# A change to a kernel

A Trainium2 kernel in raw Bass for eight cores. Each change is traced through the code before it is run; then its result is given, and at the end why.

## The inputs

From the reference program:

~~~python
D_MODEL = 1024
BATCH = 8
SEQ = 2048
DEPTH = 1
CHUNK = 64
D_RNN = D_MODEL // 2
RNN_BLOCKS = 8
RNN_BLOCK_W = D_RNN // RNN_BLOCKS
RNN_CONV_W = 4
RG_C = 8.0
ATT_HEAD_DIM = 64
D_ATT = D_MODEL // 2
N_ATT_HEADS = D_ATT // ATT_HEAD_DIM
LOOKBACK = 8
BAND = (LOOKBACK + 1) * CHUNK
REL_CLIP = 128
D_MIX = D_RNN + D_ATT
D_IN = 2 * D_RNN + 3 * D_ATT
D_FF = 2816
FFN_CONV_W = 3
EPS = 1e-6
ADA_SCALE = 0.5
NEG_INF = -1e30
kernel_name = "hybrid_rglru_chunkattn_convffn_adaln"
def setup_inputs(seed: int = 0) -> dict:
    key = jax.random.key(seed)
    ks = jax.random.split(key, 24)
    f32 = jnp.float32
    nrm = lambda k, shape, s: jax.random.normal(k, shape, f32) * s
    u = jax.random.uniform(ks[12], (DEPTH, D_RNN), f32, 0.9, 0.999)
    return {
        "x": nrm(ks[0], (BATCH, SEQ, D_MODEL), 1.0),
        "c": nrm(ks[1], (BATCH, D_MODEL), 1.0),
        "ada_w": nrm(ks[2], (DEPTH, D_MODEL, 6 * D_MODEL), ADA_SCALE * D_MODEL ** -0.5),
        "ada_b": nrm(ks[3], (DEPTH, 6 * D_MODEL), 0.02),
        "norm1_g": 1.0 + nrm(ks[4], (DEPTH, D_MODEL), 0.02),
        "w_in": nrm(ks[5], (DEPTH, D_MODEL, D_IN), D_MODEL ** -0.5),
        "rnn_conv_w": nrm(ks[6], (DEPTH, RNN_CONV_W, D_RNN), RNN_CONV_W ** -0.5),
        "rnn_conv_b": nrm(ks[7], (DEPTH, D_RNN), 0.02),
        "rg_wa": nrm(ks[8], (DEPTH, RNN_BLOCKS, RNN_BLOCK_W, RNN_BLOCK_W), RNN_BLOCK_W ** -0.5),
        "rg_ba": nrm(ks[9], (DEPTH, D_RNN), 0.02),
        "rg_wx": nrm(ks[10], (DEPTH, RNN_BLOCKS, RNN_BLOCK_W, RNN_BLOCK_W), RNN_BLOCK_W ** -0.5),
        "rg_bx": nrm(ks[11], (DEPTH, D_RNN), 0.02),
        "rg_lambda": jnp.log(u) - jnp.log1p(-u),
        "rel_bias": nrm(ks[13], (DEPTH, N_ATT_HEADS, 2 * REL_CLIP + 1), 0.5),
        "w_out": nrm(ks[14], (DEPTH, D_MIX, D_MODEL), D_MIX ** -0.5),
        "norm2_g": 1.0 + nrm(ks[15], (DEPTH, D_MODEL), 0.02),
        "w_up": nrm(ks[16], (DEPTH, D_MODEL, 2 * D_FF), D_MODEL ** -0.5),
        "ffn_conv_w": nrm(ks[17], (DEPTH, FFN_CONV_W, 2 * D_FF), FFN_CONV_W ** -0.5),
        "ffn_conv_b": nrm(ks[18], (DEPTH, 2 * D_FF), 0.02),
        "w_down": nrm(ks[19], (DEPTH, D_FF, D_MODEL), D_FF ** -0.5),
        "final_g": 1.0 + nrm(ks[20], (D_MODEL,), 0.02),
    }
~~~

## The kernel

This version passes the check below. Parts that the changes do not touch are left out, as marked.

~~~python
import contextlib
import numpy as np
import concourse.bass as bass
import concourse.mybir as mybir
from concourse.bass_utils import run_bass_kernel_spmd
F32 = mybir.dt.float32
BF16 = mybir.dt.bfloat16
ALU = mybir.AluOpType
AF = mybir.ActivationFunctionType
S = 2048
D = 1024
NCORE = 8
# ... lines 13 to 20 stand in the diff
TR = {0: (0, 1), 1: (0, 3), 2: (0, 5), 3: (0, 7), 4: (0, 7), 5: (2, 7), 6: (4, 7), 7: (6, 7)}
INP = [(p, mc, t) for p in (0, 1) for t in range(4) for mc in range(4)]
# ... lines 23 to 58 left out
ATT = att_steps()
N_ATT = len(ATT)
def build_program():
    nc = bass.Bass("TRN2", target_bir_lowering=False)
    def din(name, shape):
        return nc.dram_tensor(name, list(shape), F32, kind="ExternalInput").ap()
    xT = din("xT", [D, S])
# ... lines 66 to 76 left out
    rba = din("rba", [128, 4])
    rbx = din("rbx", [128, 4])
    rlam = din("rlam", [128, 4])
# ... lines 80 to 95 stand in the diff
        if at is None:
            at = off[0]
            off[0] += (nbytes + 31) // 32 * 32
            assert off[0] <= SB_END, (name, off[0])
        return nc.alloc_sbuf_tensor_at(name, list(shape), dt, offset=at)
    prm = alloc("prm", [128, 576], F32)
    pc = [0]
    def pslot(n):
        pc[0] += n
        assert pc[0] <= 576
        return prm[:, pc[0] - n:pc[0]]
    p_c, p_adab, p_mod = pslot(8), pslot(48), pslot(48)
    p_n1g, p_n2g, p_nfg = pslot(8), pslot(8), pslot(8)
# ... lines 109 to 119 stand in the diff
    Etab = alloc("Etab", [128, 8, 640], BF16)
    STAGE0 = off[0]
    xfull = alloc("xfull", [128, 8, 2048], F32)
    xrp = alloc("xrp", [128, 4, 2056], BF16, at=STAGE0)
    gg = alloc("gg", [128, 4, 2048], BF16, at=STAGE0 + 16448)
# ... lines 125 to 132 stand in the diff
    t_acc = alloc("t_acc", [128, 1024], F32)
    t_xcb = [alloc("t_xcb%d" % i, [128, 1024], BF16) for i in range(2)]
    t_A = [alloc("t_A%d" % i, [128, 1024], F32) for i in range(2)]
    t_B = [alloc("t_B%d" % i, [128, 1024], F32) for i in range(2)]
    t_C = [alloc("t_C%d" % i, [128, 1024], F32) for i in range(2)]
    rstd = alloc("rstd", [128, 2048], F32, at=TMP0)
    sqb = [alloc("sqb%d" % i, [128, 2048], BF16, at=TMP0 + 8192 + 4096 * i) for i in range(2)]
    wring = [alloc("wring%d" % i, [128, 8, 512], BF16) for i in range(3)]
# ... lines 141 to 162 stand in the diff
        return psum[:, i * 512 + c0:i * 512 + c0 + n]
    def banks2(i):
        return psum[:, i * 512:i * 512 + 1024]
    stack = contextlib.ExitStack()
    def sem(name):
        return stack.enter_context(nc.semaphore("s_" + name))
    prm_in, wg_in, tab_in = sem("prm_in"), sem("wg_in"), sem("tab_in")
# ... lines 170 to 193 stand in the diff
    def w_slot(kind, i):
        n = piece_no[kind, i]
        return n % 3, 16 * (n // 3 + 1)
    def w_free(pe_side, n):
        kind, i = NP[n - 3]
# ... lines 199 to 202 left out
    def sp_program(h):
# ... lines 204 to 206 left out
        for kc in range(8):
            h.dma_start(out=xfull[:, kc, :], in_=xT[kc * 128:(kc + 1) * 128, :]).then_inc(x_in[kc], 16)
# ... lines 209 to 242 stand in the diff
            while issued[0] < min(upto, len(NP)):
                n = issued[0]
                if n >= 3:
                    w_free(h, n)
                kind, i = NP[n]
                h.dma_start(out=wring[n % 3][:], in_=piece_src[kind][:, :, i * 512:(i + 1) * 512]).then_inc(w_in_s[n % 3], 16)
# ... lines 249 to 263 left out
        for what, j, k in MIX:
# ... lines 265 to 272 left out
            elif what == "R" and k in (8, 9):
# ... lines 274 to 279 left out
                h.tensor_tensor(g, g, t_B[hf][:], ALU.mult).then_inc(yr, 1)
            elif what == "M" and j + 2 < 12:
# ... lines 282 to 332 stand in the diff
                h.wait_ge(mod_v, i)
            for jj in range(4):
                j = i * 4 + jj
                for kc in range(8):
                    ins = h.matmul(bank(3, 1, j), slot[:, kc, jj * 128:(jj + 1) * 128], c_bf[:, kc:kc + 1], start=kc == 0, stop=kc == 7)
            ins.then_inc(mod_mm, 1)
        for kc in range(8):
            h.wait_ge(sq1, kc + 1)
            for t in range(4):
                ins = h.matmul(bank(4 + t), ones_bf[:], sqb[kc % 2][:, t * 512:(t + 1) * 512], start=kc == 0, stop=kc == 7)
            ins.then_inc(n1_mm, 1)
            if kc % 2 == 1:
# ... lines 345 to 347 left out
                slot, at = w_slot("ada", i)
# ... lines 349 to 369 left out
        for what, j, k in MIX:
# ... lines 371 to 408 left out
        def values(k):
# ... lines 410 to 416 left out
            for e in range(2):
                pr = slice(e * 64, (e + 1) * 64)
                hh = 2 * c + e
                h.matmul(psum[pr, ob * 512 + c0:ob * 512 + c0 + nco], vt[:, g["gkb"], hh * 64:(hh + 1) * 64], pbuf[k % 4][:, e, 0:nco],
                         start=g["first"], stop=g["last"])
            for e in range(2):
                pr = slice(e * 64, (e + 1) * 64)
                ins = h.matmul(psum[pr, db * 512 + c0:db * 512 + c0 + nco], ones_bf[:, 0:64], pbuf[k % 4][:, e, 0:nco],
                               start=g["first"], stop=g["last"])
            ins.then_inc(pv_mm, 1)
        for k in range(N_ATT + LAG):
            if k < N_ATT:
                scores(k)
            if k >= LAG:
# ... lines 431 to 527 stand in the diff
        h.activation(p_cl, p_lam, AF.Exp, scale=-1.0).then_inc(a_pre, 1)
        h.wait_ge(a_pre, 2)
        h.activation(p_cl, p_cl, AF.Ln, bias=1.0).then_inc(a_pre, 1)
        for kc in range(8):
# ... lines 532 to 534 left out
            h.activation(sqb[kc % 2][:], xfull[:, kc, :], AF.Square).then_inc(sq1, 1)
# ... lines 536 to 539 left out
        for hf in range(2):
# ... lines 541 to 566 left out
        for what, j, k in MIX:
            if what == "I":
                in_evict(j)
            elif what == "R" and k in (0, 3):
                hf = k // 3
                c = 2 * j + hf
                c0 = 8 + hf * 1024
# ... lines 574 to 580 stand in the diff
                             scale=p_cw[:, j * 4 + 3:j * 4 + 4]).then_inc(cv_a, 1)
            elif what == "R" and k in (1, 4):
# ... lines 583 to 594 left out
                h.activation(t_A[hf][:], t_A[hf][:], AF.Exp, bias=p_cl[:, j:j + 1], scale=p_cl[:, j:j + 1]).then_inc(rg_a, 1)
            elif what == "R" and k == 6:
                for hf in range(2):
                    h.wait_ge(a2, 2 * j + hf + 1)
                    h.activation(t_B[hf][:], t_B[hf][:], AF.Sqrt, bias=0.25, scale=-0.25).then_inc(rg_sq, 1)
        for k in range(N_ATT):
            nco, sb = ATT[k]["nco"], 4 * (k % 2)
            h.wait_ge(qk_mm, k + 1)
# ... lines 603 to 693 stand in the diff
        h.wait_ge(c_rdy, 1)
        h.tensor_scalar(c_bf[:], p_tmp, 0.5, None, ALU.mult).then_inc(c_rdy, 1)
        h.wait_ge(a_pre, 3)
        h.tensor_scalar(p_cl, p_cl, -4.0, None, ALU.mult).then_inc(gate_rdy, 1)
        h.tensor_scalar(p_ba, p_ba, 0.5, None, ALU.mult).then_inc(gate_rdy, 1)
        h.tensor_scalar(p_bx, p_bx, 0.5, None, ALU.mult).then_inc(gate_rdy, 1)
# ... lines 700 to 708 left out
        for hf in range(2):
# ... lines 710 to 715 left out
        def in_evict(n):
# ... lines 717 to 721 left out
            if p == 0:
                h.tensor_copy(xrp[:, mc, 8 + t * 512:8 + (t + 1) * 512], bank(n % 3)).then_inc(in_v, 1)
            elif p == 2:
                h.tensor_scalar(qs[:, mc, cs], bank(n % 3), 0.125, None, ALU.mult).then_inc(in_v, 1)
            elif p == 3:
                h.tensor_copy(ks[:, mc, cs], bank(n % 3)).then_inc(in_v, 1)
            else:
# ... lines 729 to 742 stand in the diff
                mod_add(j)
            elif k in (0, 3):
                hf = k // 3
                c = 2 * j + hf
# ... lines 747 to 753 stand in the diff
                for kk in range(3):
# ... lines 755 to 757 left out
                    if kk < 2:
                        if kk == 1:
                            h.wait_ge(cv_v, 2 * c + 1)
                        h.scalar_tensor_tensor(t_acc[:], src, wk, t_acc[:], ALU.mult, ALU.add).then_inc(cv_v, 1)
# ... lines 762 to 770 left out
            elif k in (7, 8):
# ... lines 772 to 775 left out
                h.tensor_tensor(t_C[hf][:], t_C[hf][:], t_B[hf][:], ALU.mult).then_inc(rb, 1)
# ... lines 777 to 779 left out
                if hf == 1:
# ... lines 781 to 786 stand in the diff
                u, c, qt = g["u"], g["c"], g["qt"]
                ob, db = (2, 3) if u % 2 == 0 else (6, 7)
                h.wait_ge(pv_mm, k + 1)
                if u >= 1:
                    h.wait_ge(ya, u)
                h.reciprocal(rden[:], bank(db)).then_inc(rd, 1)
                h.wait_ge(rd, u + 1)
# ... lines 794 to 874 stand in the diff
        block.gpsimd(pool_program)
# ... lines 876 to 888 left out
def prep_shared(ada_w, ada_b, norm1_g, w_in, rnn_conv_w, rnn_conv_b, rg_wa, rg_ba, rg_wx, rg_bx,
                rg_lambda, rel_bias, w_out, norm2_g, w_up, ffn_conv_w, ffn_conv_b, w_down, final_g):
    f = np.float32
    sh = {}
# ... lines 893 to 914 left out
    col = np.arange(640)[None, :]
    idx = np.clip(col - kk, -128, 128) + 128
# ... lines 917 to 927 stand in the diff
           rg_lambda, rel_bias, w_out, norm2_g, w_up, ffn_conv_w, ffn_conv_b, w_down, final_g):
    x = np.asarray(x)
# ... lines 930 to 942 left out
~~~

## The check

Each version is built for the chip and then run in the instruction-level simulator with its race detector on. The run must end, and the outputs must be finite and agree with the reference within bounds. A version can fail by a data race, a semaphore race, a deadlock, NaN or inf, wrong values, a read of memory that it has not written, or a refusal by the build. The simulator fills memory that was never written with NaN and refuses most reads of bytes that still belong to an earlier tile.

## Change 1, to the kernel above

~~~diff
--- before.py
+++ after.py
@@ -13,8 +13,7 @@
 DFF = 2816
 NFC = DFF // 128
 EPS = 1e-6
-NU = 5
-ND = 2
+NU = 4
 B0 = 16512
 SB_END = 229344
 LAG = 3
@@ -80,16 +79,15 @@
     tbias = din("tbias", [8, 128, 640])
     ident = din("ident", [128, 128])
     w_out = din("w_out", [D, D])
-    w_up = din("w_up", [D, 2 * DFF])
+    wup = din("wup", [NFC, 128, 2048])
     fcw = din("fcw", [128, 44 * 3])
     fcb = din("fcb", [128, 44])
-    w_down = din("w_down", [DFF, D])
+    wdn = din("wdn", [8, 128, NFC * 128])
+    x2d = nc.dram_tensor("x2d", [D, S], F32, kind="Internal").ap()
     outT = nc.dram_tensor("outT", [D, S], F32, kind="ExternalOutput").ap()
     ada_v = ada_w.rearrange("(kc p) n -> p kc n", p=128)
     win_v = w_in.rearrange("(kc p) n -> p kc n", p=128)
     wout_v = w_out.rearrange("(kc p) n -> p kc n", p=128)
-    wup_v = w_up.rearrange("(kc p) n -> p kc n", p=128)
-    wdn_v = w_down.rearrange("(kc p) n -> p kc n", p=128)
     off = [B0]
     def alloc(name, shape, dt, at=None):
         nbytes = int(np.prod(shape[1:])) * (4 if dt == F32 else 2)
@@ -109,11 +107,11 @@
     p_gm1, p_gm2 = pslot(8), pslot(8)
     p_cw, p_cb, p_ba, p_bx, p_lam, p_cl = pslot(16), pslot(4), pslot(4), pslot(4), pslot(4), pslot(4)
     p_tmp, p_fcw, p_fcb = pslot(8), pslot(132), pslot(44)
-    p_hz, p_halo = pslot(8), pslot(176)
     sh1, sc1, g1m = p_mod[:, 0:8], p_mod[:, 8:16], p_mod[:, 16:24]
     sh2, sc2, g2m = p_mod[:, 24:32], p_mod[:, 32:40], p_mod[:, 40:48]
+    ones_bf = alloc("ones_bf", [128, 128], BF16)
+    LOW0 = off[0]
     c_bf = alloc("c_bf", [128, 8], BF16)
-    ones_bf = alloc("ones_bf", [128, 128], BF16)
     ident_bf = alloc("ident_bf", [128, 128], BF16)
     wabd = alloc("wabd", [128, 512], BF16)
     wxbd = alloc("wxbd", [128, 512], BF16)
@@ -125,8 +123,6 @@
     qs = alloc("qs", [128, 4, 2048], BF16, at=STAGE0 + 16448 + 16384)
     ks = alloc("ks", [128, 4, 2048], BF16, at=STAGE0 + 16448 + 32768)
     off[0] = STAGE0 + 16448 + 49152
-    DL0 = STAGE0 + 16448 + 16384
-    delta1 = alloc("delta1", [128, 8, 2048], BF16, at=DL0)
     hy = alloc("hy", [128, 8, 2048], BF16)
     vt = alloc("vt", [128, 16, 512], BF16)
     TMP0 = off[0]
@@ -141,22 +137,23 @@
     pbuf = [alloc("pbuf%d" % i, [128, 2, 512], BF16) for i in range(4)]
     rden = alloc("rden", [128, 512], F32, at=TMP0)
     aring = [alloc("aring%d" % i, [128, 8, 512], BF16) for i in range(2)]
-    off[0] = STAGE0
-    h2b = [alloc("h2h%d" % i, [128, 8, 1024], BF16) for i in range(2)]
-    assert off[0] <= DL0
-    HY0 = DL0 + 32768
-    off[0] = HY0
-    sq2 = [alloc("sq2_%d" % i, [128, 1024], BF16) for i in range(2)]
-    rstd2 = alloc("rstd2", [128, 1024], F32)
-    ntmp = [alloc("ntmp%d" % i, [128, 1024], F32) for i in range(2)]
-    CACC0 = off[0]
-    cacc = [alloc("cacc%d" % i, [128, 1024], F32) for i in range(4)]
-    sq3 = [alloc("sq3_%d" % i, [128, 1024], BF16, at=CACC0 + 4096 * i) for i in range(2)]
-    assert off[0] == HY0 + 32768
-    x2h = alloc("x2h", [128, 8, 1024], F32)
-    uring = [alloc("uring%d" % i, [128, 8, 128], BF16) for i in range(NU)]
-    dring = [alloc("dring%d" % i, [128, NFC, 128], BF16) for i in range(ND)]
-    gbuf = alloc("gbuf", [128, NFC, 1024], BF16)
+    h2 = alloc("h2", [128, 8, 2048], BF16, at=STAGE0 + 32832)
+    x2t = [alloc("x2t%d" % i, [128, 8, 512], F32, at=STAGE0 + 98368 + 16384 * i) for i in range(3)]
+    sq2 = [alloc("sq2_%d" % i, [128, 512], BF16, at=STAGE0 + 65600 + 1024 * i) for i in range(2)]
+    rstd2 = [alloc("rstd2_%d" % i, [128, 512], F32, at=STAGE0 + 65600 + 2048 + 2048 * i) for i in range(2)]
+    ntmp = [alloc("ntmp%d" % i, [128, 512], F32, at=STAGE0 + 65600 + 6144 + 2048 * i) for i in range(4)]
+    uring = [alloc("uring%d" % i, [128, 8, 256], BF16, at=LOW0 + 4096 * i) for i in range(NU)]
+    gbuf = alloc("gbuf", [128, NFC, 2048], BF16, at=STAGE0 + 65600)
+    CA0 = STAGE0 + 65600 + 90112
+    ca0 = [[alloc("ca0_%d%d" % (i, k), [128, 1024], F32, at=CA0 + 4096 * (2 * i + k)) for k in range(2)] for i in range(2)]
+    ca1 = [alloc("ca1_%d" % k, [128, 1024], F32, at=CA0 + 4096 * (4 + k)) for k in range(2)]
+    WD1 = LOW0 + 4096 * NU
+    WD2 = CA0 + 24576
+    assert WD2 == STAGE0 + 180288 and WD2 + 3 * 5632 <= SB_END and WD1 + 5 * 5632 <= STAGE0 + 32832
+    wdt = [alloc("wdt%d" % m, [128, NFC, 128], BF16, at=WD2 + 5632 * m if m < 3 else WD1 + 5632 * (m - 3)) for m in range(8)]
+    x2f = [alloc("x2f%d" % i, [128, 8, 512], F32, at=STAGE0 + 32832 + 16384 * i) for i in range(2)]
+    sq3 = [alloc("sq3_%d" % i, [128, 512], BF16, at=LOW0 + 1024 * i) for i in range(2)]
+    rstd3 = [alloc("rstd3_%d" % i, [128, 512], F32, at=LOW0 + 2048 + 2048 * i) for i in range(2)]
     psum = nc.alloc_psum_tensor("psum", [128, 4096], F32)
     psv = psum.rearrange("p (b n) -> p b n", n=512)
     def bank(i, n=512, c0=0):
@@ -170,24 +167,23 @@
     x_in = [sem("x_in%d" % i) for i in range(8)]
     w_in_s = [sem("w_in%d" % i) for i in range(3)]
     a_in = [sem("a_in%d" % i) for i in range(2)]
-    x2_in = [sem("x2_in%d" % i) for i in range(8)]
-    nx_in = [sem("nx_in%d" % i) for i in range(2)]
+    x2_in = [sem("x2_in%d" % i) for i in range(3)]
+    x2_st = [sem("x2_st%d" % i) for i in range(4)]
     u_in = [sem("u_in%d" % i) for i in range(NU)]
-    d_in = [sem("d_in%d" % i) for i in range(ND)]
-    out_st = [sem("out_st%d" % i) for i in range(8)]
+    wd_in = [sem("wd_in%d" % i) for i in range(8)]
+    xf_in = [[sem("xf_in%d_%d" % (i, k)) for k in range(2)] for i in range(2)]
+    out_st = [sem("out_st%d" % i) for i in range(2)]
     cst, c_rdy, gate_rdy, mod_v, gm1_r, xn = (sem(n) for n in ("cst", "c_rdy", "gate_rdy", "mod_v", "gm1_r", "xn"))
     a_pre, sq1, rs1, h1 = (sem(n) for n in ("a_pre", "sq1", "rs1", "h1"))
     n1_mm, mod_mm, in_mm, in_a, in_v = (sem(n) for n in ("n1_mm", "mod_mm", "in_mm", "in_a", "in_v"))
     cv_a, cv_v, xc, rg_mm, rg_t, rg_i, rg_a, rg_sq = (sem(n) for n in ("cv_a", "cv_v", "xc", "rg_mm", "rg_t", "rg_i", "rg_a", "rg_sq"))
     gx, rb, hs, a2, yr = (sem(n) for n in ("gx", "rb", "hs", "a2", "yr"))
     etm, qk_mm, ex, pv_mm, rd, ya = (sem(n) for n in ("etm", "qk_mm", "ex", "pv_mm", "rd", "ya"))
-    gm2_r, out_mm, op_a, op_v, x2a, sq2s, n2_mm, rs2, nt, h2s = (
-        sem(n) for n in ("gm2_r", "out_mm", "op_a", "op_v", "x2a", "sq2s", "n2_mm", "rs2", "nt", "h2s"))
-    up_mm, hza, ci, hzv, cm1, cm, ch1, ch, si, gmul = (
-        sem(n) for n in ("up_mm", "hza", "ci", "hzv", "cm1", "cm", "ch1", "ch", "si", "gmul"))
-    nd1, nsq, nmm, rs2b, nd2 = (sem(n) for n in ("nd1", "nsq", "nmm", "rs2b", "nd2"))
-    dn_mm, dv, xd, fsq, f_mm, rsf, fsc_v, fsc_a, fsc_p = (
-        sem(n) for n in ("dn_mm", "dv", "xd", "fsq", "f_mm", "rsf", "fsc_v", "fsc_a", "fsc_p"))
+    gm2_r, out_mm, x2v, sq2s, n2_mm, rs2, nt, h2s = (
+        sem(n) for n in ("gm2_r", "out_mm", "x2v", "sq2s", "n2_mm", "rs2", "nt", "h2s"))
+    up_mm, ci, cm1, cm, si, gmul = (sem(n) for n in ("up_mm", "ci", "cm1", "cm", "si", "gmul"))
+    dn_mm, dv, fsq, f_mm, rsf, fsc_v, fsc_a, fsc_p = (
+        sem(n) for n in ("dn_mm", "dv", "fsq", "f_mm", "rsf", "fsc_v", "fsc_a", "fsc_p"))
     NP = [(kind, i) for kind, n in (("ada", 4), ("win", 5), ("wout", 2)) for i in range(n)]
     piece_no = {k: n for n, k in enumerate(NP)}
     piece_src = {"ada": ada_v, "win": win_v, "wout": wout_v}
@@ -209,34 +205,38 @@
         h.wait_ge(pv_mm, N_ATT)
         h.wait_ge(ya, 16)
         h.wait_ge(yr, 8)
-        for kc in range(8):
-            h.dma_start(out=x2h[:, kc, :], in_=xT[kc * 128:(kc + 1) * 128, 0:1024]).then_inc(x2_in[kc], 16)
-        for hf in range(2):
-            if hf == 0:
-                for p in range(2):
-                    for kc in range(8):
-                        n = 8 * p + kc
-                        if n < 2:
-                            h.wait_ge(h2s, 8)
-                        elif p == 0 or kc < 2:
-                            h.wait_ge(nsq, n - 1)
-                        if p == 1 and kc >= 2:
-                            h.wait_ge(h2s, 8 + kc - 1)
-                        h.dma_start(out=ntmp[kc % 2][:], in_=xT[kc * 128:(kc + 1) * 128, 1024:2048]).then_inc(nx_in[kc % 2], 16)
-            for m in range(8):
-                if hf == 1 and m % 3 == 2:
-                    h.wait_ge(fsc_p, m // 3 + 1)
-                elif hf == 1:
-                    h.wait_ge(fsc_v, 8 + m - m // 3 + (m % 3 != 2))
+        def load_x(t):
+            for m in range(8):
+                h.dma_start(out=x2t[t % 3][:, m, :], in_=xT[m * 128:(m + 1) * 128, t * 512:(t + 1) * 512]).then_inc(x2_in[t % 3], 16)
+        for t in range(3):
+            load_x(t)
+        for t in range(4):
+            for m in range(8):
+                h.wait_ge(x2v, 8 * t + m + 1)
+                h.dma_start(out=x2d[m * 128:(m + 1) * 128, t * 512:(t + 1) * 512], in_=x2t[t % 3][:, m, :]).then_inc(x2_st[t], 16)
+            if t == 0:
+                h.wait_ge(nt, 8)
+                h.wait_ge(x2_st[0], 128)
+                load_x(3)
+        def load_x2(t):
+            h.wait_ge(x2_st[t], 128)
+            for m in range(8):
+                h.dma_start(out=x2f[t % 2][:, m, :], in_=x2d[m * 128:(m + 1) * 128, t * 512:(t + 1) * 512]).then_inc(xf_in[t % 2][m // 4], 16)
+        h.wait_ge(up_mm, 8 * NFC)
+        load_x2(0)
+        load_x2(1)
+        for t in range(4):
+            for m in range(8):
+                if m % 4 == 3:
+                    h.wait_ge(fsc_p, 2 * t + m // 4 + 1)
                 else:
-                    h.wait_ge(fsc_v, m + 1)
-                h.dma_start(out=outT[m * 128:(m + 1) * 128, hf * 1024:(hf + 1) * 1024], in_=x2h[:, m, :]).then_inc(out_st[m], 16)
-            if hf == 0:
-                for kc in range(8):
-                    h.wait_ge(out_st[kc], 16)
-                    h.dma_start(out=x2h[:, kc, :], in_=xT[kc * 128:(kc + 1) * 128, 1024:2048]).then_inc(x2_in[kc], 16)
-        for m in range(8):
-            h.wait_ge(out_st[m], 32)
+                    h.wait_ge(fsc_v, 6 * t + m - m // 4 + 1)
+                h.dma_start(out=outT[m * 128:(m + 1) * 128, t * 512:(t + 1) * 512], in_=x2f[t % 2][:, m, :]).then_inc(out_st[t % 2], 16)
+            if t + 2 < 4:
+                h.wait_ge(out_st[t % 2], 128)
+                load_x2(t + 2)
+        for i in range(2):
+            h.wait_ge(out_st[i], 256)
     def pool_program(h):
         issued = [0]
         def issue_pieces(upto):
@@ -282,51 +282,54 @@
                 issue_a(j + 2)
             elif what == "I" and j in (48, 64):
                 issue_pieces(issued[0] + 1)
-        h.wait_ge(out_mm, 32)
-        dn = [0]
-        def issue_d():
-            n = dn[0]
-            if n >= ND:
-                h.wait_ge(dn_mm, 2 * (n - ND + 1))
-            m = n % 8
-            for ka, kb in ((0, 8), (8, 16), (16, 22)):
-                h.dma_start(out=dring[n % ND][:, ka:kb, :], in_=wdn_v[:, ka:kb, m * 128:(m + 1) * 128]).then_inc(d_in[n % ND], 16)
-            dn[0] += 1
+        h.wait_ge(pv_mm, N_ATT)
         un = [0]
         def issue_u(upto):
-            while un[0] < min(upto, 2 * 2 * NFC):
+            while un[0] < min(upto, NFC):
                 n = un[0]
-                f, part = (n // 2) % NFC, n % 2
                 if n >= NU:
-                    h.wait_ge(up_mm, n - NU + 1)
-                h.dma_start(out=uring[n % NU][:], in_=wup_v[:, :, part * DFF + f * 128:part * DFF + (f + 1) * 128]).then_inc(u_in[n % NU], 16)
+                    h.wait_ge(up_mm, 8 * (n - NU + 1))
+                h.dma_start(out=uring[n % NU][:].rearrange("p k n -> p (k n)"), in_=wup[n]).then_inc(u_in[n % NU], 16)
                 un[0] += 1
-        def gate(f, hf):
-            k = hf * NFC + f
+        def issue_d(m):
+            h.dma_start(out=wdt[m][:].rearrange("p k n -> p (k n)"), in_=wdn[m]).then_inc(wd_in[m], 16)
+        issue_u(NU)
+        for t in range(4):
+            for m in range(8):
+                i = 8 * t + m
+                if m == 0:
+                    h.wait_ge(rs2, 2 * t + 2)
+                if i >= 4:
+                    h.wait_ge(h2s, i - 3)
+                h.wait_ge(x2v, i + 1)
+                h.tensor_tensor(ntmp[i % 4][:], x2t[t % 3][:, m, :], rstd2[t % 2][:], ALU.mult).then_inc(nt, 1)
+            if t == 2:
+                for m in range(3):
+                    issue_d(m)
+        def gate(f, half):
+            k = 2 * f + half
             h.wait_ge(si, k + 1)
-            h.wait_ge(ch, 2 * k + 2)
-            h.wait_ge(cm, 2 * k + 2)
-            if hf == 1:
-                h.wait_ge(dn_mm, 16)
-            h.tensor_tensor(gbuf[:, f, :], cacc[f % 2][:], cacc[2 + f % 2][:], ALU.mult).then_inc(gmul, 1)
-        issue_u(NU)
-        issue_d()
-        for hf in range(2):
-            for f in range(NFC):
-                issue_u(2 * (hf * NFC + f) + NU)
-                issue_u(2 * (hf * NFC + f) + 1 + NU)
-                if f > 0:
-                    gate(f - 1, hf)
-            gate(NFC - 1, hf)
-            for m in range(8):
-                if dn[0] < min(hf * 8 + m + ND, 16):
-                    issue_d()
-        for m in (2, 5):
-            h.wait_ge(fsc_a, m // 3 + 1)
-            h.wait_ge(rsf, 2 * 2)
-            h.tensor_tensor(x2h[:, m, :], x2h[:, m, :], rstd2[:], ALU.mult).then_inc(fsc_p, 1)
+            h.wait_ge(cm, 4 * f + 2 + half + 1)
+            if f == 0 and half == 0:
+                h.wait_ge(h2s, 32)
+                for t in range(4):
+                    h.wait_ge(x2_st[t], 128)
+            h.tensor_tensor(gbuf[:, f, half * 1024:(half + 1) * 1024], ca0[f % 2][half][:], ca1[half][:], ALU.mult).then_inc(gmul, 1)
+        h.wait_ge(out_mm, 32)
+        for f in range(NFC):
+            gate(f, 0)
+            gate(f, 1)
+            issue_u(f + 1 + NU)
+            if f < 5:
+                issue_d(3 + f)
+        for t in range(4):
+            for m in (3, 7):
+                h.wait_ge(fsc_a, 2 * t + m // 4 + 1)
+                h.wait_ge(rsf, 2 * t + 2)
+                x = x2f[t % 2][:, m, :]
+                h.tensor_tensor(x, x, rstd3[t % 2][:], ALU.mult).then_inc(fsc_p, 1)
     def pe_program(h):
-        h.wait_ge(cst, 3)
+        h.wait_ge(cst, 1)
         def mod_piece(i, slot, ready, landed, at):
             h.wait_ge(landed, at)
             if i >= 1:
@@ -431,97 +434,90 @@
                 values(k - LAG)
         h.wait_ge(ya, 16)
         h.wait_ge(yr, 8)
-        def n2_sum(m):
-            h.wait_ge(sq2s, m + 1)
-            for t in range(2):
-                ins = h.matmul(bank(6 + t), ones_bf[:], sq2[m % 2][:, t * 512:(t + 1) * 512], start=m == 0, stop=m == 7)
-            ins.then_inc(n2_mm, 1)
-        for m in range(8):
-            slot, at = w_slot("wout", m // 4)
+        def n2_sum(i):
+            t, m = i // 8, i % 8
+            h.wait_ge(sq2s, i + 1)
+            if m == 0 and t >= 2:
+                h.wait_ge(rs2, 2 * (t - 2) + 1)
+            h.matmul(bank(6 + t % 2), ones_bf[:], sq2[i % 2][:], start=m == 0, stop=m == 7).then_inc(n2_mm, 1)
+        for i in range(2):
+            slot, at = w_slot("wout", i)
             h.wait_ge(w_in_s[slot], at)
-            mo = (m % 4) * 128
-            for t in range(4):
-                g = m * 4 + t
-                if g >= 3 and (g - 3) % 2 == 0:
-                    h.wait_ge(op_a, (g - 3) // 2 + 1)
-                elif g >= 3:
-                    h.wait_ge(op_v, (g - 3) // 2 + 1)
+        for t in range(4):
+            for m in range(8):
+                g = t * 8 + m
+                slot, at = w_slot("wout", m // 4)
+                mo = (m % 4) * 128
+                if g >= 6:
+                    h.wait_ge(x2v, g - 5)
                 for kc in range(8):
                     y = gg[:, kc, t * 512:(t + 1) * 512] if kc < 4 else hy[:, kc, t * 512:(t + 1) * 512]
-                    ins = h.matmul(bank((80 + g) % 3), wring[slot][:, kc, mo:mo + 128], y, start=kc == 0, stop=kc == 7)
+                    ins = h.matmul(bank(g % 6), wring[slot][:, kc, mo:mo + 128], y, start=kc == 0, stop=kc == 7)
                 ins.then_inc(out_mm, 1)
-            if m >= 1:
-                n2_sum(m - 1)
-        n2_sum(7)
-        def norm2_sum(kc):
-            h.wait_ge(nsq, kc + 1)
-            for t in range(2):
-                ins = h.matmul(bank(4 + t), ones_bf[:], sq2[kc % 2][:, t * 512:(t + 1) * 512], start=kc == 0, stop=kc == 7)
-            ins.then_inc(nmm, 1)
-        def last_sum(hf, m):
-            b = 2 if hf == 0 else 4
-            h.wait_ge(fsq, 8 * hf + m + 1)
-            for t in range(2):
-                ins = h.matmul(bank(b + t), ones_bf[:], sq3[m % 2][:, t * 512:(t + 1) * 512], start=m == 0, stop=m == 7)
-            ins.then_inc(f_mm, 1)
-        for hf in range(2):
-            for f in range(NFC):
-                for part in range(2):
-                    n = 2 * (hf * NFC + f) + part
-                    b0 = (n % 3) * 2
-                    h.wait_ge(u_in[n % NU], 16 * (n // NU + 1))
-                    if n < 3:
-                        h.wait_ge(op_a, 16)
-                        h.wait_ge(op_v, 16)
-                    else:
-                        h.wait_ge(cm, n - 2)
-                    if n == 0:
-                        for kc in range(8):
-                            h.wait_ge(h2s, kc + 1)
-                            for t in range(2):
-                                ins = h.matmul(bank(b0 + t), uring[n % NU][:, kc, :], h2b[hf][:, kc, t * 512:(t + 1) * 512], start=kc == 0, stop=kc == 7)
-                    else:
-                        if hf == 1 and f == 0:
-                            h.wait_ge(h2s, 16)
-                            h.wait_ge(rsf, 2)
-                        for t in range(2):
-                            for kc in range(8):
-                                ins = h.matmul(bank(b0 + t), uring[n % NU][:, kc, :], h2b[hf][:, kc, t * 512:(t + 1) * 512], start=kc == 0, stop=kc == 7)
-                    ins.then_inc(up_mm, 1)
-            if hf == 0:
-                h.wait_ge(rs2, 2)
-            h.wait_ge(cm, 44 * (hf + 1))
-            side = norm2_side("pe") if hf == 0 else iter(())
-            for m in range(8):
-                n = hf * 8 + m
-                h.wait_ge(d_in[n % ND], 48 * (n // ND + 1))
-                for t in range(2):
-                    dg = 2 * n + t
-                    if dg >= 2:
-                        h.wait_ge(dv, dg - 1)
-                    for kc in range(NFC):
-                        if m == 0 and t == 0 and kc in (0, 16, 20):
-                            h.wait_ge(gmul, hf * NFC + {0: 16, 16: 20, 20: 22}[kc])
-                        ins = h.matmul(bank(6 + t), dring[n % ND][:, kc, :], gbuf[:, kc, t * 512:(t + 1) * 512], start=kc == 0, stop=kc == NFC - 1)
-                    ins.then_inc(dn_mm, 1)
-                    for _ in range(2):
-                        u = next(side, ("", 0))
-                        if u[0] == "sum":
-                            norm2_sum(u[1])
-                if m >= 1:
-                    last_sum(hf, m - 1)
-            last_sum(hf, 7)
-    def norm2_side(engine):
-        yield ("load", 0)
-        for kc in range(8):
-            yield ("first", kc)
-            if kc >= 1:
-                yield ("sum", kc - 1)
-        yield ("sum", 7)
-        yield ("load", 8)
-        yield ("rstd", 0)
-        for kc in range(8):
-            yield ("second", kc)
+                if g >= 2:
+                    n2_sum(g - 2)
+        def up_tile(f, part, t):
+            for kc in range(8):
+                ins = h.matmul(bank(4 * part + t), uring[f % NU][:, kc, part * 128:(part + 1) * 128], h2[:, kc, t * 512:(t + 1) * 512],
+                               start=kc == 0, stop=kc == 7)
+            ins.then_inc(up_mm, 1)
+        h.wait_ge(u_in[0], 16)
+        for part in range(2):
+            for t in range(3):
+                if part == 0 and t == 0:
+                    h.wait_ge(h2s, 8)
+                    h.wait_ge(x2v, 31)
+                elif part == 0 and t == 1:
+                    h.wait_ge(h2s, 16)
+                    h.wait_ge(x2v, 32)
+                elif part == 0:
+                    h.wait_ge(h2s, 24)
+                up_tile(0, part, t)
+            if part == 0:
+                n2_sum(30)
+                n2_sum(31)
+        h.wait_ge(h2s, 32)
+        up_tile(0, 0, 3)
+        up_tile(0, 1, 3)
+        for f in range(1, NFC):
+            h.wait_ge(u_in[f % NU], 16 * (f // NU + 1))
+            for part in range(2):
+                h.wait_ge(cm, 4 * (f - 1) + 2 * part + 2)
+                for t in range(4):
+                    up_tile(f, part, t)
+        def last_sum(i):
+            t, m = i // 8, i % 8
+            h.wait_ge(fsq, i + 1)
+            if m == 0 and t >= 2:
+                h.wait_ge(rsf, 2 * (t - 2) + 1)
+            h.matmul(bank(6 + t % 2), ones_bf[:], sq3[i % 2][:], start=m == 0, stop=m == 7).then_inc(f_mm, 1)
+        def down_part(dg, ka, kb):
+            t, m = dg // 8, dg % 8
+            for kc in range(ka, kb):
+                ins = h.matmul(bank(dg % 6), wdt[m][:, kc, :], gbuf[:, kc, t * 512:(t + 1) * 512], start=kc == 0, stop=kc == NFC - 1)
+            if kb == NFC:
+                ins.then_inc(dn_mm, 1)
+        h.wait_ge(cm, 4 * (NFC - 1) + 2)
+        h.wait_ge(gmul, 2 * (NFC - 1))
+        h.wait_ge(wd_in[0], 16)
+        down_part(0, 0, NFC - 1)
+        h.wait_ge(wd_in[1], 16)
+        down_part(1, 0, NFC - 1)
+        h.wait_ge(gmul, 2 * NFC)
+        down_part(0, NFC - 1, NFC)
+        down_part(1, NFC - 1, NFC)
+        for dg in range(2, 32):
+            if dg < 8:
+                h.wait_ge(wd_in[dg], 16)
+            if dg == 4:
+                h.wait_ge(cm, 4 * NFC)
+            if dg >= 6:
+                h.wait_ge(dv, dg - 5)
+            down_part(dg, 0, NFC)
+            if dg >= 3:
+                last_sum(dg - 3)
+        for i in range(29, 32):
+            last_sum(i)
     def act_program(h):
         h.wait_ge(prm_in, 192)
         h.activation(p_tmp, p_c, AF.Tanh, scale=0.5).then_inc(a_pre, 1)
@@ -574,7 +570,7 @@
                 if c == 0:
                     h.wait_ge(in_a, int(EV_A[15]))
                     h.wait_ge(in_v, int(EV_V[15]))
-                    h.wait_ge(cst, 7)
+                    h.wait_ge(cst, 5)
                 else:
                     h.wait_ge(xc, c)
                 h.activation(t_acc[:], xrp[:, j, c0:c0 + 1024], AF.Identity, bias=p_cb[:, j:j + 1],
@@ -603,91 +599,68 @@
             if k >= 4:
                 h.wait_ge(pv_mm, k - 3)
             h.activation(pbuf[k % 4][:, :, 0:nco], psv[:, sb:sb + 2, 0:nco], AF.Exp).then_inc(ex, 1)
-        for m in range(8):
-            for t in (0, 2):
-                g = m * 4 + t
-                h.wait_ge(out_mm, g + 1)
-                h.activation(delta1[:, m, t * 512:(t + 1) * 512], bank((80 + g) % 3), AF.Copy, scale=g1m[:, m:m + 1]).then_inc(op_a, 1)
-            h.wait_ge(x2a, m + 1)
-            if m >= 2:
-                h.wait_ge(n2_mm, m - 1)
-            h.activation(sq2[m % 2][:], x2h[:, m, :], AF.Square).then_inc(sq2s, 1)
-        h.wait_ge(n2_mm, 8)
-        h.activation(rstd2[:], banks2(6), AF.Ln, bias=EPS, scale=1.0 / D).then_inc(rs2, 1)
-        h.wait_ge(rs2, 1)
-        h.activation(rstd2[:], rstd2[:], AF.Exp, scale=-0.5).then_inc(rs2, 1)
-        for kc in range(8):
-            h.wait_ge(nt, kc + 1)
-            h.activation(h2b[0][:, kc, :], ntmp[kc % 2][:], AF.Identity, bias=sh2[:, kc:kc + 1]).then_inc(h2s, 1)
-        def silu(f, hf):
-            n = 2 * (hf * NFC + f)
-            h.wait_ge(cm, n + 1)
-            h.wait_ge(ch, n + 1)
-            h.activation(cacc[f % 2][:], cacc[f % 2][:], AF.Silu).then_inc(si, 1)
-        def side_unit(u):
-            what, kc = u
-            if what == "first":
-                h.wait_ge(nd1, kc + 1)
-                if kc >= 2:
-                    h.wait_ge(nmm, kc - 1)
-                h.activation(sq2[kc % 2][:], ntmp[kc % 2][:], AF.Square).then_inc(nsq, 1)
-            elif what == "rstd":
-                h.wait_ge(nmm, 8)
-                h.activation(rstd2[:], banks2(4), AF.Ln, bias=EPS, scale=1.0 / D).then_inc(rs2b, 1)
-                h.wait_ge(rs2b, 1)
-                h.activation(rstd2[:], rstd2[:], AF.Exp, scale=-0.5).then_inc(rs2b, 1)
-            elif what == "second":
-                h.wait_ge(nt, 8 + kc + 1)
-                h.activation(h2b[1][:, kc, :], ntmp[kc % 2][:], AF.Identity, bias=sh2[:, kc:kc + 1]).then_inc(h2s, 1)
-        for hf in range(2):
-            for f in range(NFC):
-                for part in range(2):
-                    n = 2 * (hf * NFC + f) + part
-                    cidx = part * NFC + f
-                    pu = banks2((n % 3) * 2)
-                    hz = p_hz[:, (n % 2) * 4:(n % 2) * 4 + 4]
-                    hwr = hf * 88 + 2 * cidx
-                    h.wait_ge(up_mm, n + 1)
-                    if n >= 2:
-                        h.wait_ge(ch, n - 1)
-                    h.activation(hz[:, 2:4], pu[:, 0:2], AF.Copy).then_inc(hza, 1)
-                    h.activation(p_halo[:, hwr:hwr + 2], pu[:, 1022:1024], AF.Copy).then_inc(hza, 1)
-                    k = hf * NFC + f
-                    if k >= 2:
-                        h.wait_ge(gmul, k - 1)
-                    if hf == 1 and f == 0:
-                        h.wait_ge(f_mm, 8)
-                    h.activation(cacc[part * 2 + f % 2][:], pu, AF.Identity, bias=p_fcb[:, cidx:cidx + 1],
-                                 scale=p_fcw[:, cidx * 3 + 2:cidx * 3 + 3]).then_inc(ci, 1)
-                    if part == 1:
-                        silu(f, hf)
-            side = norm2_side("act") if hf == 0 else iter(())
-            for m in range(8):
-                for t in range(2):
-                    for _ in range(2):
-                        side_unit(next(side, ("", 0)))
-                h.wait_ge(dv, 2 * (hf * 8 + m) + 2)
-                if m == 0:
-                    h.wait_ge(gmul, NFC * (hf + 1))
-                if m >= 2:
-                    h.wait_ge(f_mm, 8 * hf + m - 1)
-                h.activation(sq3[m % 2][:], x2h[:, m, :], AF.Square).then_inc(fsq, 1)
-            b = 2 if hf == 0 else 4
-            h.wait_ge(f_mm, 8 * hf + 8)
-            if hf == 0:
-                h.wait_ge(nt, 16)
+        for t in range(4):
+            for m in range(8):
+                i = 8 * t + m
+                h.wait_ge(x2v, i + 1)
+                if i >= 2:
+                    h.wait_ge(n2_mm, i - 1)
+                h.activation(sq2[i % 2][:], x2t[t % 3][:, m, :], AF.Square).then_inc(sq2s, 1)
+            h.wait_ge(n2_mm, 8 * t + 8)
+            if t >= 2:
+                h.wait_ge(nt, 8 * (t - 1))
+            h.activation(rstd2[t % 2][:], bank(6 + t % 2), AF.Ln, bias=EPS, scale=1.0 / D).then_inc(rs2, 1)
+            h.wait_ge(rs2, 2 * t + 1)
+            h.activation(rstd2[t % 2][:], rstd2[t % 2][:], AF.Exp, scale=-0.5).then_inc(rs2, 1)
+            for m in range(8):
+                i = 8 * t + m
+                if i == 0:
+                    h.wait_ge(gm2_r, 1)
+                h.wait_ge(nt, i + 1)
+                h.activation(h2[:, m, t * 512:(t + 1) * 512], ntmp[i % 4][:], AF.Identity, bias=sh2[:, m:m + 1],
+                             scale=p_gm2[:, m:m + 1]).then_inc(h2s, 1)
+        def conv_first(f, part, half):
+            cidx = part * NFC + f
+            ca = ca0[f % 2][half] if part == 0 else ca1[half]
+            b0 = 4 * part + 2 * half
+            if f == 0:
+                h.wait_ge(up_mm, (2, 7, 5, 8)[2 * part + half])
             else:
-                h.wait_ge(fsc_v, 8)
-            h.activation(rstd2[:], banks2(b), AF.Ln, bias=EPS, scale=1.0 / D).then_inc(rsf, 1)
-            h.wait_ge(rsf, 2 * hf + 1)
-            h.activation(rstd2[:], rstd2[:], AF.Exp, scale=-0.5).then_inc(rsf, 1)
-            if hf == 1:
-                for m in (2, 5):
-                    h.activation(x2h[:, m, :], x2h[:, m, :], AF.Copy, scale=p_nfg[:, m:m + 1]).then_inc(fsc_a, 1)
+                h.wait_ge(up_mm, 8 * f + 4 * part + 2 * half + 2)
+            if part == 0 and f >= 2:
+                h.wait_ge(gmul, 2 * (f - 2) + half + 1)
+            elif part == 1 and f >= 1:
+                h.wait_ge(gmul, 2 * (f - 1) + half + 1)
+            h.activation(ca[:], banks2(b0), AF.Identity, bias=p_fcb[:, cidx:cidx + 1], scale=p_fcw[:, cidx * 3 + 2:cidx * 3 + 3]).then_inc(ci, 1)
+        def silu(f, half):
+            h.wait_ge(cm, 4 * f + half + 1)
+            h.activation(ca0[f % 2][half][:], ca0[f % 2][half][:], AF.Silu).then_inc(si, 1)
+        for f in range(NFC):
+            conv_first(f, 0, 0)
+            conv_first(f, 0, 1)
+            silu(f, 0)
+            conv_first(f, 1, 0)
+            silu(f, 1)
+            conv_first(f, 1, 1)
+        for t in range(4):
+            for m in range(8):
+                i = 8 * t + m
+                h.wait_ge(dv, i + 1)
+                if i >= 2:
+                    h.wait_ge(f_mm, i - 1)
+                h.activation(sq3[i % 2][:], x2f[t % 2][:, m, :], AF.Square).then_inc(fsq, 1)
+            h.wait_ge(f_mm, 8 * t + 8)
+            if t >= 2:
+                h.wait_ge(fsc_v, 6 * (t - 1))
+                h.wait_ge(fsc_p, 2 * (t - 1))
+            h.activation(rstd3[t % 2][:], bank(6 + t % 2), AF.Ln, bias=EPS, scale=1.0 / D).then_inc(rsf, 1)
+            h.wait_ge(rsf, 2 * t + 1)
+            h.activation(rstd3[t % 2][:], rstd3[t % 2][:], AF.Exp, scale=-0.5).then_inc(rsf, 1)
+            for m in (3, 7):
+                x = x2f[t % 2][:, m, :]
+                h.activation(x, x, AF.Copy, scale=p_nfg[:, m:m + 1]).then_inc(fsc_a, 1)
     def dve_program(h):
         h.memset(ones_bf[:], 1.0).then_inc(cst, 1)
-        h.memset(p_hz, 0.0).then_inc(cst, 1)
-        h.memset(p_halo, 0.0).then_inc(cst, 1)
         h.wait_ge(prm_in, 192)
         h.wait_ge(a_pre, 1)
         h.scalar_tensor_tensor(p_tmp, p_tmp, 1.0, p_c, ALU.add, ALU.mult).then_inc(c_rdy, 1)
@@ -729,14 +702,7 @@
                 h.tensor_copy(vt[:, mc, :], bank(n % 3)).then_inc(in_v, 1)
         for n in range(32):
             in_evict(n)
-        started = False
         for what, j, k in MIX:
-            if what == "I" and not started:
-                started = True
-                h.wait_ge(tab_in, 32)
-                for hh in range(8):
-                    h.memset(Etab[0:64, hh, 576:640], -30000.0).then_inc(etm, 1)
-                    h.memset(Etab[64:128, hh, 0:64], -30000.0).then_inc(etm, 1)
             if what == "I":
                 in_evict(j)
             elif what == "M":
@@ -747,7 +713,7 @@
                 if c == 0:
                     h.wait_ge(in_a, int(EV_A[15]))
                     h.wait_ge(in_v, int(EV_V[15]))
-                    h.wait_ge(cst, 7)
+                    h.wait_ge(cst, 5)
                 h.wait_ge(cv_a, c + 1)
                 if c >= 2:
                     h.wait_ge(rg_mm, 2 * c - 2)
@@ -781,6 +747,10 @@
                     h.wait_ge(hs, c)
                 init = 0.0 if hf == 0 else t_B[0][:, 1023:1024]
                 h.tensor_tensor_scan(t_B[hf][:], t_A[hf][:], t_C[hf][:], init, ALU.mult, ALU.add).then_inc(hs, 1)
+        h.wait_ge(tab_in, 32)
+        for hh in range(8):
+            h.memset(Etab[0:64, hh, 576:640], -30000.0).then_inc(etm, 1)
+            h.memset(Etab[64:128, hh, 0:64], -30000.0).then_inc(etm, 1)
         for k in range(N_ATT):
             g = ATT[k]
             if g["last"]:
@@ -794,81 +764,48 @@
                 h.tensor_tensor(hy[:, 4 + c, qt * 512:(qt + 1) * 512], bank(ob), rden[:], ALU.mult).then_inc(ya, 1)
         h.wait_ge(mod_v, 12)
         h.scalar_tensor_tensor(p_gm2, sc2, 1.0, p_n2g, ALU.add, ALU.mult).then_inc(gm2_r, 1)
-        for m in range(8):
-            for t in (1, 3):
-                g = m * 4 + t
+        for t in range(4):
+            for m in range(8):
+                g = t * 8 + m
+                x = x2t[t % 3][:, m, :]
                 h.wait_ge(out_mm, g + 1)
-                h.tensor_scalar(delta1[:, m, t * 512:(t + 1) * 512], bank((80 + g) % 3), g1m[:, m:m + 1], None, ALU.mult).then_inc(op_v, 1)
-            h.wait_ge(x2_in[m], 16)
-            h.wait_ge(op_a, 2 * m + 1)
-            h.wait_ge(op_v, 2 * m + 1)
-            h.tensor_tensor(x2h[:, m, :], x2h[:, m, :], delta1[:, m, 0:1024], ALU.add).then_inc(x2a, 1)
-        h.wait_ge(rs2, 2)
-        h.wait_ge(gm2_r, 1)
-        h.wait_ge(x2a, 8)
-        for kc in range(8):
-            if kc >= 2:
-                h.wait_ge(h2s, kc - 1)
-            h.scalar_tensor_tensor(ntmp[kc % 2][:], x2h[:, kc, :], p_gm2[:, kc:kc + 1], rstd2[:], ALU.mult, ALU.mult).then_inc(nt, 1)
-        def side_unit(u):
-            what, kc = u
-            d = delta1[:, kc % 8, 1024:2048]
-            b = ntmp[kc % 2]
-            if what == "first":
-                h.wait_ge(nx_in[kc % 2], 16 * (kc // 2 + 1))
-                if kc == 0:
-                    h.wait_ge(op_a, 16)
-                    h.wait_ge(op_v, 16)
-                h.tensor_tensor(b[:], b[:], d, ALU.add).then_inc(nd1, 1)
-            elif what == "second":
-                h.wait_ge(nx_in[kc % 2], 64 + 16 * (kc // 2 + 1))
-                h.tensor_tensor(b[:], b[:], d, ALU.add).then_inc(nd2, 1)
-                h.wait_ge(nd2, kc + 1)
-                h.wait_ge(rs2b, 2)
-                h.scalar_tensor_tensor(b[:], b[:], p_gm2[:, kc:kc + 1], rstd2[:], ALU.mult, ALU.mult).then_inc(nt, 1)
-        for hf in range(2):
-            for f in range(NFC):
-                for part in range(2):
-                    n = 2 * (hf * NFC + f) + part
-                    cidx = part * NFC + f
-                    pu = banks2((n % 3) * 2)
-                    ca = cacc[part * 2 + f % 2]
-                    hz = p_hz[:, (n % 2) * 4:(n % 2) * 4 + 4]
-                    hrd = (1 - hf) * 88 + 2 * cidx
-                    w0 = p_fcw[:, cidx * 3 + 0:cidx * 3 + 1]
-                    w1 = p_fcw[:, cidx * 3 + 1:cidx * 3 + 2]
-                    if hf == 1:
-                        h.wait_ge(hza, 2 * (n - 2 * NFC) + 2)
-                    if n >= 2:
-                        h.wait_ge(ch, n - 1)
-                    h.tensor_copy(hz[:, 0:2], p_halo[:, hrd:hrd + 2]).then_inc(hzv, 1)
-                    h.wait_ge(ci, n + 1)
-                    h.scalar_tensor_tensor(ca[:, 2:1024], pu[:, 1:1023], w1, ca[:, 2:1024], ALU.mult, ALU.add).then_inc(cm1, 1)
-                    h.wait_ge(cm1, n + 1)
-                    h.scalar_tensor_tensor(ca[:, 2:1024], pu[:, 0:1022], w0, ca[:, 2:1024], ALU.mult, ALU.add).then_inc(cm, 1)
-                    h.wait_ge(hzv, n + 1)
-                    h.wait_ge(hza, 2 * n + 2)
-                    h.scalar_tensor_tensor(ca[:, 0:2], hz[:, 1:3], w1, ca[:, 0:2], ALU.mult, ALU.add).then_inc(ch1, 1)
-                    h.wait_ge(ch1, n + 1)
-                    h.scalar_tensor_tensor(ca[:, 0:2], hz[:, 0:2], w0, ca[:, 0:2], ALU.mult, ALU.add).then_inc(ch, 1)
-            side = norm2_side("dve") if hf == 0 else iter(())
-            for m in range(8):
-                if hf == 1:
-                    h.wait_ge(x2_in[m], 32)
-                    h.tensor_tensor(x2h[:, m, :], x2h[:, m, :], delta1[:, m, 1024:2048], ALU.add).then_inc(xd, 1)
-                    h.wait_ge(xd, m + 1)
-                for t in range(2):
-                    dg = 2 * (hf * 8 + m) + t
-                    xt = x2h[:, m, t * 512:(t + 1) * 512]
-                    h.wait_ge(dn_mm, dg + 1)
-                    h.scalar_tensor_tensor(xt, bank(6 + t), g2m[:, m:m + 1], xt, ALU.mult, ALU.add).then_inc(dv, 1)
-                    for _ in range(2):
-                        side_unit(next(side, ("", 0)))
-            h.wait_ge(rsf, 2 * hf + 2)
-            h.wait_ge(dv, 16 * (hf + 1))
-            for m in range(8):
-                if hf == 0 or m % 3 != 2:
-                    h.scalar_tensor_tensor(x2h[:, m, :], x2h[:, m, :], p_nfg[:, m:m + 1], rstd2[:], ALU.mult, ALU.mult).then_inc(fsc_v, 1)
+                if m == 0:
+                    h.wait_ge(x2_in[t % 3], 128 * (t // 3 + 1))
+                h.scalar_tensor_tensor(x, bank(g % 6), g1m[:, m:m + 1], x, ALU.mult, ALU.add).then_inc(x2v, 1)
+        def conv(f, part, half):
+            cidx = part * NFC + f
+            n = 4 * f + 2 * part + half
+            ca = ca0[f % 2][half] if part == 0 else ca1[half]
+            w0 = p_fcw[:, cidx * 3 + 0:cidx * 3 + 1]
+            w1 = p_fcw[:, cidx * 3 + 1:cidx * 3 + 2]
+            b = 2048 * part + 1024 * half
+            a1, a0 = (1, 2) if half == 0 else (0, 0)
+            h.wait_ge(ci, n + 1)
+            h.scalar_tensor_tensor(ca[:, a1:1024], psum[:, b + a1 - 1:b + 1023], w1, ca[:, a1:1024], ALU.mult, ALU.add).then_inc(cm1, 1)
+            h.wait_ge(cm1, n + 1)
+            h.scalar_tensor_tensor(ca[:, a0:1024], psum[:, b + a0 - 2:b + 1022], w0, ca[:, a0:1024], ALU.mult, ALU.add).then_inc(cm, 1)
+        for f in range(NFC):
+            for part in range(2):
+                for half in range(2):
+                    conv(f, part, half)
+        def last_scale(t):
+            h.wait_ge(rsf, 2 * t + 2)
+            h.wait_ge(dv, 8 * t + 8)
+            for m in range(8):
+                if m % 4 != 3:
+                    x = x2f[t % 2][:, m, :]
+                    h.scalar_tensor_tensor(x, x, p_nfg[:, m:m + 1], rstd3[t % 2][:], ALU.mult, ALU.mult).then_inc(fsc_v, 1)
+        for t in range(4):
+            for m in range(8):
+                dg = 8 * t + m
+                x = x2f[t % 2][:, m, :]
+                h.wait_ge(dn_mm, dg + 1)
+                if m % 4 == 0:
+                    h.wait_ge(xf_in[t % 2][m // 4], 64 * (t // 2 + 1))
+                h.scalar_tensor_tensor(x, bank(dg % 6), g2m[:, m:m + 1], x, ALU.mult, ALU.add).then_inc(dv, 1)
+                if t >= 1 and m == 3:
+                    last_scale(t - 1)
+        last_scale(3)
     with stack:
         block = stack.enter_context(nc.Block())
         block.sync(sp_program)
@@ -917,11 +854,13 @@
     sh["tbias"] = np.ascontiguousarray(np.asarray(rel_bias[0], f)[:, idx])
     sh["ident"] = np.eye(128, dtype=f)
     sh["w_out"] = np.ascontiguousarray(np.asarray(w_out[0], f))
-    sh["w_up"] = np.ascontiguousarray(np.asarray(w_up[0], f))
+    wu = np.asarray(w_up[0], f).reshape(8, 128, 2, NFC, 128)
+    sh["wup"] = np.ascontiguousarray(wu.transpose(3, 1, 0, 2, 4).reshape(NFC, 128, 2048))
     fw = np.asarray(ffn_conv_w[0], f)
     sh["fcw"] = np.ascontiguousarray(fw.reshape(3, 44, 128).transpose(2, 1, 0).reshape(128, 132))
     sh["fcb"] = _fm(ffn_conv_b[0])
-    sh["w_down"] = np.ascontiguousarray(np.asarray(w_down[0], f))
+    wd = np.asarray(w_down[0], f).reshape(NFC, 128, 8, 128)
+    sh["wdn"] = np.ascontiguousarray(wd.transpose(2, 1, 0, 3).reshape(8, 128, NFC * 128))
     return sh
 _NC_CACHE = {}
 def kernel(x, c, ada_w, ada_b, norm1_g, w_in, rnn_conv_w, rnn_conv_b, rg_wa, rg_ba, rg_wx, rg_bx,
~~~

### Trace

1. The diff in order.
   - NU is 4 and ND goes.
   - `wup` and `wdn` are repacked inputs, and `x2d` is an internal DRAM tensor.
   - `p_hz` and `p_halo` go. `ones_bf` moves below LOW0.
   - `delta1` and the half-sequence buffers give way to `h2`, `x2t`, `sq2`, `rstd2`, `ntmp`, `uring`, `gbuf`, `ca0`, `ca1`, `wdt`, `x2f`, `sq3`, `rstd3`.
   - Semaphores are renamed.
   - The tails of SP, Pool, PE, ACT and DVE are rewritten.
   - `cst` waits go 3 to 1 and 7 to 5.
   - The Etab memsets move behind MIX.
   - The host packs weights.

2. Map in bytes. B0 16512 + prm 2304 + ones 256 gives LOW0 = 19072. Adding 32 + 256 + 1024 + 1024 + 10240 gives STAGE0 = 31648. Relative to STAGE0: xrp 0, gg 16448, qs 32832, ks 49216, hy 65600, vt 98368, TMP0 114752, t_* to 147520, wring to 172096, pbuf to 180288, aring to 196672. `wdt[2]` ends at 197184, absolute 228832, under 229344. WD1 starts at 3808 and five tiles end at 31968, under 32832. All three parts of the assert hold.

3. `cst`: two memsets with an increment are removed, and 3 to 1 and 7 to 5 both drop by two. The remaining four increments lie in omitted lines, and the old constant 7 already counted them. The counts agree.

4. Etab memsets: still `wait_ge(tab_in, 32)`, 16 increments of `etm`, now before DVE's attention loop. Could a MIX step on PE need `etm`? The scores are called after MIX; the line waiting on `etm` is omitted. No printed line forms a cycle.

5. Does `uring` (LOW0 to STAGE0+3808) overwrite live data? It covers c_bf, ident, wabd, wxbd, Etab and the head of xrp. Pool first runs `h.wait_ge(pv_mm, N_ATT)`. The last pv matmul follows the mod, gate and score matmuls on PE, and the Trainium skill's TensorE page says matmuls finish in program order. The xrp convolution feeds `xc` and those gates. Closed.

6. `x2t` covers vt, t_* and rden, 98368 to 147520. SP waits `pv_mm`, `ya` 16, `yr` 8 first. Slot 0 is reloaded for t=3 after `nt` 8 and `x2_st[0]` 128. Is ACT's Square of slot 0 finished? `nt` 8 needs `rs2` 2, hence `n2_mm` 8, hence `sq2s` 8. DVE then waits `x2_in[0]` at 256. Closed.

7. `sq2`, `rstd2`, `ntmp` sit at 65600 to 79936, inside hy rows 0 to 3 (to 81984). The out projection reads only `hy[:, kc]` for kc of 4 and up, and gg below. ACT's first Square waits `x2v` 1, after PE's in-projection reads. Live rows are untouched.

8. Out projection: bank g%6, with `x2v` at g-5 from g=6. For g=6 bank 0 needs `x2v` 1; for g=31 bank 1 needs 26, the read of g=25. n2 sums use banks 6 and 7; t=2 waits `rs2` 1, t=3 waits 3. PE waits `ya` 16 before touching attention's banks. The ACT ring waits `n2_mm` i-1 for two sq2 slots, and Pool `h2s` i-3 for four ntmp slots. `rstd2` at t=2 waits `nt` 8, at t=3 `nt` 16. Progress: n2_sum(7) follows g=9, so `n2_mm` 8 does not depend on `h2s`. No cycle.

9. First up tiles. Order: (0,0), (0,1), (0,2), n2_sum 30 and 31, (1,0), (1,1), (1,2), (0,3), (1,3). Bank 0 last held g=30, closed by `x2v` 31; bank 1 held g=31, closed by 32. Bank 6 was read by the t=2 Ln; `h2s` 24 implies `rs2` 6. Bank 7 comes after `h2s` 32, implying `rs2` 8. ACT's table (2, 7, 5, 8): part 0 half 0 needs tile two, half 1 needs (0,3) as the seventh, part 1 half 0 the fifth, half 1 the eighth. Correct. `h2s` 24 comes before ACT's t=3 squares, so PE can reach n2_sum(30). No deadlock.

10. Convolution. DVE half 1 starts at b-1 and b-2, reading bank 1 (or 5). Might PE already be rewriting that bank? PE for f waits `cm` 4(f-1)+2 before part 0 and 4(f-1)+4 before part 1, both halves done. ACT and DVE overlap on banks: while DVE reads 1 to 3, ACT is at 4, 5; while DVE reads 5 to 7, ACT is at 0, 1. While DVE handles half 0, ACT reads other banks. No bank is shared. Half 0 skips columns 0 and 1 as zero padding requires. ci order n=0..3 matches on both engines, and `cm1` orders the two DVE steps.

11. `ca0` reuse waits `gmul` 2(f-2)+half+1, and `ca1` waits 2(f-1)+half+1; Pool's k is 2f+half, so both name the right gate. f=21: gate half 1 waits `si` 44, `cm` 88. `gbuf` covers hy, vt, x2t and wring[0]; before its first write Pool holds `out_mm` 32, `h2s` 32 and all `x2_st` 128. `ca0` and `ca1` lie on wring 1, 2 and pbuf; `up_mm` 2 follows `x2v` 32. Closed.

12. Weights. Piece n waits `up_mm` 8(n-3), eight tiles per f. `wdt` 0 to 2 land on aring after its PE reads; 3 to 7 land on xrp and gg after `out_mm` 32. Host transpose (f, p, kc, part, n) matches `uring[:, kc, part*128:]`; (m, p, kc, n) matches `wdt`. The casting DMAs are issued from GpSimd, which the skill's DMA page requires.

13. Down projection. Banks 0 to 3 follow `cm` 86. last_sum(0) at dg=3 writes bank 6 before the printed `cm` 88 wait at dg=4: a race with DVE? PE has already waited `gmul` 44, whose last gate waited `cm` 88. Closed. dg=6 waits `dv` 1; dg=31 waits 26. `x2f` replaces h2 after `up_mm` 176, and `sq3`/`rstd3` replace uring after `dv` 1.

14. Final counts: `fsc_v` is 6t+m-m//4+1, giving 1, 2, 3 for m=0..2 and 4, 5, 6 for m=4..6; `fsc_p` is 2 per t. `xf_in` gets 64 per four DMAs. t=2 loads need t=0 outputs, which need last_scale(0) at dg=11; PE reaches dg=11 with `dv` 6. t=3 loads need last_scale(1) at dg=19, with t=2 already loaded. last_sum(24) at dg=27 then proceeds. `rstd3` at t=2 waits `fsc_v` 6 and `fsc_p` 2. The chain runs through.

15. Nothing stayed open. The riskiest new access is the bank 6 write of last_sum(0), closed by `h.wait_ge(gmul, 2 * NFC)`. Omitted `etm` and `cst` lines leave a small doubt. The forecast is a pass.

Verdict before the run: it passes the check (chance of passing: 87 in 100).

### Result

The version passed the check. It also gave the right result on a Trainium2 chip.

## Why change 1 passed

A near version failed with a data race:

~~~text
PsumBankConflict: PSUM bank conflict (core 0): DVE READ(psum) and the earlier PE WRITE(psum) both use PSUM bank 0, partitions 0-31, and nothing orders them: the earlier instruction is PE instruction #2272 and engine DVE is only synchronized with PE instructions through #2260.
Prior Instruction I-3612 :  PE Matmult out=[dt.float32@psum_set:[[4096, 128], [1, 512]]] in=[dt.bfloat16@h2_79_set+2048:[[16384, 128], [1, 512]], dt.bfloat16@uring0_91_set+256:[[2048, 128], [1, 128]]] start_tensor_calc=False stop_tensor_calc=False tile_size=(128, 128) tile_position=(0, 0) 
[cut]
~~~

From that version to this one:

~~~diff
--- before.py
+++ after.py
@@ -467,5 +467,5 @@
                 if part == 0 and t == 0:
                     h.wait_ge(h2s, 8)
-                    h.wait_ge(x2v, 28)
+                    h.wait_ge(x2v, 31)
                 elif part == 0 and t == 1:
                     h.wait_ge(h2s, 16)
~~~

The easiest place to break is the hand-over of PSUM banks from the out projection to the first up tiles. The last out tile in `bank(g % 6)` at bank 0 is g=30. DVE reads it and then raises `x2v` to 31. `up_tile(0, 0, 0)` writes bank 0 next, and `h.wait_ge(x2v, 31)` holds it until that read is done.

The near version waited for 28, which covers only g=27. `n2_sum(29)` had already carried PE to `x2v` 30 through `sq2s` 30, so just the read of g=30 was unordered.

The message fits. `h2` at +2048 with `uring0` at +256 is kc=1 of part 0, t=0, writing bank 0. The DVE read is likely g=30's. If the ids count matmuls only, #2260 is g=30's last matmul: one of `n2_sum(28)`, eight of g=31, one of `n2_sum(29)` and kc=0 lead to #2272.

The rule is in the message, and in the Trainium skill's PSUM page: two engines must not touch one bank and quadrant unordered. Bank 1 has `h.wait_ge(x2v, 32)`. The checked version also ran correctly on a chip.

The trace in hindsight. The forecast was right. Step 9 decided it: "Bank 0 last held g=30, closed by `x2v` 31" names the very line that differs in the near version. Step 10 is loose in two places: while DVE reads banks 5 to 7, ACT may also have gone on to banks 2 and 3, and in half 0 the `w1` tap skips only column 0. Step 15 ranked the bank 6 write of `last_sum(0)` as riskiest; `h.wait_ge(gmul, 2 * NFC)`, 44, does close it, since the last gate waits `cm` 88. Steps 3 and 4 rested on left-out lines: the other `cst` increments and the line that waits on `etm`. The pass settles both doubts for the simulator, and the right result on the chip agrees.

To carry over. When a phase takes over PSUM banks that another phase used in rotation, find for each bank the last tile that held it and check that the first new write waits for that tile's read count, not for an earlier one.
